# A change to a kernel

A Trainium2 kernel in Tile for eight cores. Each change is traced through the code before it is run; then its result is given, and at the end why.

## The inputs

From the reference program:

~~~python
D_MODEL = 2048
BATCH = 1
SEQ = 512
DEPTH = 1
N_META = 16
BLOCK_Q = 128
SB_HEADS = 8
SB_HEAD_DIM = 128
SB_WIDTH = SB_HEADS * SB_HEAD_DIM
DIFF_HEADS = 8
DIFF_QK_DIM = 64
DIFF_V_DIM = 2 * DIFF_QK_DIM
DIFF_QK_WIDTH = DIFF_HEADS * 2 * DIFF_QK_DIM
DIFF_WIDTH = DIFF_HEADS * DIFF_V_DIM
MIX_WIDTH = SB_WIDTH + DIFF_WIDTH
IN_SIZES = (SB_WIDTH, SB_WIDTH, SB_WIDTH, SB_WIDTH,
            DIFF_QK_WIDTH, DIFF_QK_WIDTH, DIFF_WIDTH, DIFF_WIDTH)
IN_WIDTH = 4 * SB_WIDTH + 2 * DIFF_QK_WIDTH + 2 * DIFF_WIDTH
ROPE_THETA = 500000.0
ROT_DIM = DIFF_QK_DIM // 4
RMS_EPS = 1e-6
SUBLN_EPS = 1e-5
kernel_name = "hybrid_stickbreak_diffattn_layer"
_drawn_inputs = setup_float32
def setup_float32(seed: int = 0) -> dict:
    key = jax.random.key(0)
    ks = jax.random.split(key, 13)
    f32 = jnp.float32
    x = jax.random.normal(ks[0], (BATCH, SEQ, D_MODEL), f32)
    meta = jax.random.normal(ks[1], (N_META, D_MODEL), f32)
    norm_w = 1.0 + 0.02 * jax.random.normal(ks[2], (DEPTH, D_MODEL), f32)
    w_in = jax.random.normal(ks[3], (DEPTH, D_MODEL, IN_WIDTH), f32) * D_MODEL ** -0.5
    q_norm_w = 1.0 + 0.02 * jax.random.normal(ks[4], (DEPTH, DIFF_QK_DIM), f32)
    k_norm_w = 1.0 + 0.02 * jax.random.normal(ks[5], (DEPTH, DIFF_QK_DIM), f32)
    lambda_q1 = 0.1 * jax.random.normal(ks[6], (DEPTH, DIFF_QK_DIM), f32)
    lambda_k1 = 0.1 * jax.random.normal(ks[7], (DEPTH, DIFF_QK_DIM), f32)
    lambda_q2 = 0.1 * jax.random.normal(ks[8], (DEPTH, DIFF_QK_DIM), f32)
    lambda_k2 = 0.1 * jax.random.normal(ks[9], (DEPTH, DIFF_QK_DIM), f32)
    subln_w = 1.0 + 0.02 * jax.random.normal(ks[10], (DEPTH, DIFF_V_DIM), f32)
    w_out = jax.random.normal(ks[11], (DEPTH, MIX_WIDTH, D_MODEL), f32) * MIX_WIDTH ** -0.5
    return {"x": x, "meta": meta, "norm_w": norm_w, "w_in": w_in,
            "q_norm_w": q_norm_w, "k_norm_w": k_norm_w,
            "lambda_q1": lambda_q1, "lambda_k1": lambda_k1,
            "lambda_q2": lambda_q2, "lambda_k2": lambda_k2,
            "subln_w": subln_w, "w_out": w_out}
def setup_float32(seed=0):
    import zlib
    import numpy as np
    out = dict(_drawn_inputs(seed))
    spreads = {}
    factors = {'norm_w': 3.761,
     'q_norm_w': 8.0,
     'k_norm_w': 8.0,
     'lambda_q1': 6.971,
     'lambda_k2': 8.0,
     'subln_w': 22.897}
    for name, (base, spread) in spreads.items():
        noise = np.random.default_rng([zlib.crc32(name.encode()), seed]).standard_normal(out[name].shape)
        drawn = base * np.exp(spread * noise) if base else spread * noise
        out[name] = __import__('jax').numpy.asarray(drawn.astype(out[name].dtype))
    for name, factor in factors.items():
        out[name] = (out[name] * factor).astype(out[name].dtype)
    return out
def setup_inputs():
    return {k: jnp.asarray(v).astype(jnp.bfloat16) for k, v in setup_float32(0).items()}
~~~

## The kernel

This version passes the check below.

~~~python
import math
from contextlib import ExitStack
import ml_dtypes
import numpy as np
from concourse import mybir
import concourse.bass as bass
from concourse.libnrt import PhysicalAddress, logical_to_physical_core_id, get_dma_mask_from_physical
AF = mybir.ActivationFunctionType
ALU = mybir.AluOpType
AX = mybir.AxisListType
BF = mybir.dt.bfloat16
FH = mybir.dt.float16
F32 = mybir.dt.float32
ORDER = """
D00 D01 C0 S00 S10 S20 S30 RB RB RB D10 KD DE0 D11 KD DE3 KD KS KS S21 DE1 DQ0 S01 S31 DQ0 DE2 DQ1 KD DW0 DW1 DQ0 S11 V20 SE2 DW3 SE3 DQ3 DQ3 SE1 SE0 DQ1 DW2 V10 DQ2 DQ3 DQ4 DQ1 V21 SS2 C1 KV DW4 DQ2 DQ2 SS2 DF0 VE2 C1 SS3 V00 TD0 SS3 SS1 DF3 DQ4 SS3 DF2 TD0 DF1 DQ4 TD3 SS2 V11 TD3 TD1 KV TD1 DF4 SS0 G20 SS2 SS3 SS0 SS1 TD2 Kd Kd TD2 V01 SD31 SD31 VE1 SD31 C1 G21 SS2 SS0 G30 SS3 GE2 SS0 SS1 SD30 KV VE0 SD30 G31 SS1 V30 KV SD30 W3 SD11 SD20 GE3 SD11 T30 V31 SD11 SS1 SD20 GE2 SD20 T30 SD21 GE3 VE3 T20 SD21 SD10 T31 G10 SD21 T20 T10 SD01 T31 PV3 SD10 SD10 W2 W1 T21 PV3 T21 SD01 G11 PV3 PV3 SD01 T10 SS0 T11 PV3 GE1 PV3 GE1 T11 SD00 SD00 SD00 PV2 PV3 PV3 T00 W0 PV1 PV2 PV3 PV2 G00 PV2 PV2 PV1 PV1 T00 PV1 PV1 T01 PV2 T01 PV1 G01 GE0 PV2 PV0 PV1 PV2 GE0 PV1 O30 PV2 PV0 PV0 O31 PV0 PV0 PV1 PV0 PV0 O31 O20 O21 PV0 O10 O11 O21 PV0 Y0 O00 O11 O01 O01 Y1
"""
def input_shard_spec():
    eight = ("core_a", "core_b", "hbm")
    return {"w_out": (None, None, eight), "x": (None, None, eight), "meta": (None, eight), "norm_w": (None, eight)}
def _consts():
    pos = np.arange(528, dtype=np.float64)
    inv = 500000.0 ** (-np.arange(0, 16, 2, dtype=np.float64) / 16)
    ang = pos[:, None] * inv[None, :]
    c, s = np.cos(ang), np.sin(ang)
    row = np.concatenate([c, c, -s, s], axis=1)
    tab = np.zeros((128, 5, 32), np.float32)
    for b in range(4):
        tab[:, b] = row[16 + 128 * b:16 + 128 * (b + 1)]
    tab[112:, 4] = row[:16]
    ident = np.eye(128, dtype=np.float32)
    q = np.arange(128)[:, None]
    k = np.arange(128)[None, :]
    m_sb = np.where(k < q, 0.0, 1.0).astype(np.float32)
    m_df = np.where(k <= q, 0.0, -1e30).astype(np.float32)
    cst = np.concatenate([ident, m_sb, m_df], axis=1)
    return tab.reshape(128, 160), cst.astype(ml_dtypes.bfloat16)
def kernel(tc, ins, outs):
    nc = tc.nc
    x, meta, w, wo, out = ins["x"], ins["meta"], ins["w_in"], ins["w_out"], outs[0]
    tab_np, cst_np = _consts()
    tab_d = nc.inline_tensor(tab_np)
    cst_d = nc.inline_tensor(cst_np)
    lam_init = 0.8 - 0.6 * math.exp(0.0)
    SEGS = [(4, 5), (0, 1), (2, 6), (3, 7)]
    with tc.sbuf_pool(name="sbuf", bufs=1) as pool, tc.sbuf_pool(name="work", bufs=2) as wk, \
            tc.psum_pool(name="pst", bufs=2) as pst, tc.psum_pool(name="psa", bufs=3) as psa, \
            tc.psum_pool(name="pss", bufs=1) as pss, tc.psum_pool(name="psm", bufs=1) as psm:
        pid = nc.sync.partition_id()
        xs = pool.tile([128, 4, 256], BF, name="xs")
        wt = pool.tile([128, 16, 8, 128], BF, name="wt")
        mt = pool.tile([128, 256], BF, name="mt")
        idt = pool.tile([128, 128], BF, name="idt")
        ident = idt[:]
        mk = pool.tile([128, 2, 528], BF, name="mk")
        idh = pool.tile([128, 128], FH, name="idh")
        tab = pool.tile([128, 5, 2, 16], F32, name="tab")
        nwb = pool.tile([128, 2], BF, name="nwb")
        wq = pool.tile([128, 2, 64], BF, name="wq")
        lv = pool.tile([128, 4, 64], BF, name="lv")
        sub = pool.tile([128, 1], BF, name="sub")
        subc = pool.tile([128, 1], F32, name="subc")
        Ss = [pool.tile([128, 17 + 128 * (b + 1)], F32, name=f"S{b}") for b in range(4)]
        wot = pool.tile([128, 16, 256], BF, name="wot")
        xv = x[0].rearrange("(b p) d -> p b d", p=128)
        wv = w[0].rearrange("(k p) (s c) -> p k s c", p=128, s=8)
        nc.scalar.dma_start(out=xs[:], in_=xv)
        nc.scalar.dma_start(out=ident, in_=cst_d[:, 0:128])
        nc.scalar.dma_start(out=nwb[:], in_=ins["norm_w"][0].rearrange("(j p) -> p j", p=128))
        nc.vector.memset(mt[:], 0.0)
        nc.scalar.dma_start(out=mt[112:128, :], in_=meta[:, :])
        def load_w(p, j):
            for g in SEGS[p]:
                nc.sync.dma_start(out=wt[:, j::2, g, :], in_=wv[:, j::2, g, bass.ds(pid * 128, 128)])
        def hold_w(p, j):
            for g in SEGS[p]:
                nc.gpsimd.memset(wt[0:1, j, g, 0:1], 0.0)
        mhalf = pool.tile([128, 8], F32, name="mhalf")
        half = pool.tile([128, 1], F32, name="half")
        nwT = pool.tile([128, 2], F32, name="nwT")
        xTm = pool.tile([128, 8, 32], FH, name="xTm")
        xm = [[pool.tile([128, 256], FH, name=f"xm{j}{h}") for h in range(2)] for j in range(2)]
        xmm = pool.tile([128, 2, 16], FH, name="xmm")
        xTp = [[pool.tile([128, 8, 256], FH, name=f"xTp{j}{h}") for h in range(2)] for j in range(2)]
        ssp = pool.tile([128, 5], F32, name="ssp")
        ssa = pool.tile([128, 8, 5], F32, name="ssa")
        mraw = pool.tile([128, 128], FH, name="mraw")
        mrawv = pool.tile([128, 2, 128], FH, name="mrawv")
        rrh = pool.tile([128, 5], FH, name="rrh")
        rrB = pool.tile([128, 512], F32, name="rrB")
        rrM = pool.tile([128, 16], F32, name="rrM")
        aws = [pool.tile([128, 240 + 128 * b + 16], BF, name=f"aw{b}") for b in range(4)]
        wws = [pool.tile([128, 240 + 128 * b + 16], BF, name=f"ww{b}") for b in range(4)]
        PARTS = {b: ((1, 2, 3, 4, 5, 6), (7,)) if b else ((1, 2), (3, 4, 5, 6), (7,)) for b in (3, 2, 1, 0)}
        yall = {b: [pool.tile([128, len(p), 256], BF, name=f"yall{b}{p[0]}") for p in PARTS[b]] for b in PARTS}
        ysem = {bp: 4 + i for i, bp in enumerate((b, p) for b in PARTS for p in PARTS[b])}
        qkB = [pool.tile([128, 2, 128], FH, name=f"qkB{b}") for b in range(5)]
        sbT = [[pool.tile([128, 256], FH, name=f"sbT{s}{h}") for h in range(2)] for s in range(2)]
        sbM = pool.tile([128, 16], FH, name="sbM")
        qkD = [pool.tile([128, 3, 128], FH, name=f"qkD{b}") for b in range(5)]
        raw = [pool.tile([128, 256], FH, name=f"raw{b}") for b in range(5)]
        rw = [pool.tile([128, 256], FH, name=f"rw{b}") for b in range(5)]
        wqk = pool.tile([128, 4, 64], BF, name="wqk")
        m4 = pool.tile([128, 8], F32, name="m4")
        m4e = pool.tile([128, 8], F32, name="m4e")
        vv = [pool.tile([128, 2, 128], BF, name=f"vv{b}") for b in range(5)]
        gss = [pool.tile([128, 4], F32, name=f"gss{b}") for b in range(5)]
        gse = [pool.tile([128, 4], F32, name=f"gse{b}") for b in range(5)]
        rst = [pool.tile([128, 4], F32, name=f"rst{b}") for b in range(5)]
        rr = pool.tile([128, 8], F32, name="rr")
        ms = pool.tile([128, 8], F32, name="ms")
        sst = pool.tile([128, 5], F32, name="sst")
        hr = pool.tile([128, 4], F32, name="hr")
        ls = pool.tile([128, 2], F32, name="ls")
        le = pool.tile([128, 2], F32, name="le")
        nlam = pool.tile([128, 1], F32, name="nlam")
        mps = psm.tile([128, 3, 16], F32, name="mps")
        acc1 = [psa.tile([128, 2, 256], F32, name="acc") for _ in range(2)]
        def wseg(k, p):
            a, b = SEGS[p]
            return wt[:, k, a:b + 1:(b - a), :]
        def xk(k, b):
            return xTp[k % 2][b // 2][:, k // 2, (b % 2) * 128:(b % 2 + 1) * 128]
        def xmk(k):
            return xTm[:, k // 2, (k % 2) * 16:(k % 2 + 1) * 16]
        ET = mybir.EngineType
        load_w(0, 0)
        order = ExitStack()
        order.enter_context(tc.manual_schedule(engines={ET.PE, ET.Activation, ET.DVE, ET.Pool, ET.SP}))
        warm = pool.tile([128, 512], BF, name="warm")
        nc.gpsimd.memset(warm[:], 0.0)
        wps = psa.tile([128, 512], F32, name="acc")
        def heat(n):
            for _ in range(n):
                nc.tensor.matmul(wps[:], warm[:, 0:128], warm[:], start=True, stop=True, skip_group_check=True)
        with tc.collective(replica_groups=[list(range(8))],
                           shared_outs=[t[:] for tt in xTp for t in tt] + [xTm[:], ssa[:]], sems=6) as cc:
            xsem = cc.sems
            def gather(i, dst, src):
                cc.remote_dma_broadcast_einops(dst, src, remote_sem=xsem[i], repeat="R p f -> S p R f")
                cc.wait_inc(xsem[i], 16, acquire=[dst])
            nc.scalar.preload_act_table_set("exp_and_others")
            nc.vector.tensor_copy(nwT[:], nwb[:])
            heat(4)
            for j in range(2):
                for h in range(2):
                    tp = pst.tile([128, 256], BF, name="tp")
                    for b in range(2):
                        nc.tensor.transpose(tp[:, b * 128:(b + 1) * 128], xs[:, 2 * h + b, j * 128:(j + 1) * 128], ident)
                    nc.vector.tensor_scalar_mul(xm[j][h][:], tp[:], nwT[:, j:j + 1])
            gather(0, xTp[0][0][:], xm[0][0][:])
            gather(1, xTp[0][1][:], xm[0][1][:])
            for b in range(4):
                jk = wk.tile([128, 256], BF, name="junka")
                nc.scalar.activation(jk[:], xs[:, b, :], AF.Square, accum_out=ssp[:, b:b + 1])
            jk = wk.tile([128, 256], BF, name="junka")
            nc.scalar.activation(jk[:], mt[:], AF.Square, accum_out=ssp[:, 4:5])
            tp = pst.tile([128, 2, 128], BF, name="tp")
            for j in range(2):
                nc.tensor.transpose(tp[:, j, :], mt[:, j * 128:(j + 1) * 128], ident)
            nc.vector.tensor_mul(xmm[:], tp[:, :, 112:128], nwT[:].unsqueeze(2).broadcast_to([128, 2, 16]))
            hold_w(1, 0)
            hold_w(0, 1)
            for tl in (mraw, mrawv):
                nc.gpsimd.memset(tl[:], 0.0)
            for b in range(4):
                nc.gpsimd.memset(qkD[b][0:64, 0, :], 0.0)
                nc.gpsimd.memset(qkD[b][64:128, 2, :], 0.0)
            nc.gpsimd.memset(mk[:, :, 0:400], 0.0)
            for tl in aws + wws:
                nc.gpsimd.memset(tl[:, 0:112], 0.0)
            for b in range(4):
                nc.gpsimd.memset(Ss[b][:, 16 + 128 * (b + 1):17 + 128 * (b + 1)], 1.0)
            gather(4, ssa[:], ssp[:])
            gather(5, xTm[:], xmm[:].rearrange("p j t -> p (j t)"))
            gather(2, xTp[1][0][:], xm[1][0][:])
            gather(3, xTp[1][1][:], xm[1][1][:])
            hold_w(1, 1)
            load_w(1, 0)
            load_w(0, 1)
            nc.sync.dma_start(out=wq[:, 0, :], in_=ins["q_norm_w"][0].partition_broadcast(128))
            nc.sync.dma_start(out=wq[:, 1, :], in_=ins["k_norm_w"][0].partition_broadcast(128))
            nc.sync.dma_start(out=tab[:].rearrange("p a b c -> p (a b c)"), in_=tab_d[:, :])
            load_w(1, 1)
            nc.sync.dma_start(out=mk[:, :, 400:528], in_=cst_d[:, 128:384].rearrange("p (s c) -> p s c", s=2))
            load_w(2, 0)
            for i, n in enumerate(["lambda_q1", "lambda_k1", "lambda_q2", "lambda_k2"]):
                nc.sync.dma_start(out=lv[:, i, :], in_=ins[n][0].partition_broadcast(128))
            nc.sync.dma_start(out=sub[:], in_=ins["subln_w"].rearrange("o p -> p o"))
            load_w(2, 1)
            load_w(3, 0)
            load_w(3, 1)
            nc.sync.dma_start(out=wot[:], in_=wo[0].rearrange("(t p) c -> p t c", p=128))
            for t_, v_ in ((mhalf, -0.5), (half, 0.5), (ms, 1.0)):
                nc.vector.memset(t_[:], v_)
            nc.vector.tensor_copy(idh[:], ident)
            nc.vector.tensor_reduce(sst[:], ssa[:].rearrange("p r c -> p c r"), AX.X, ALU.add)
            nc.vector.tensor_scalar(ms[:, 0:5], sst[:], 1.0 / 2048, 1e-6, ALU.mult, ALU.add)
            nc.gpsimd.tensor_tensor(rr[:, 0:5], ms[:, 0:5], mhalf[:, 0:5], ALU.pow)
            nc.vector.tensor_scalar_mul(m4[:], ms[:], 4.0 / 128)
            nc.vector.tensor_scalar_mul(m4e[:], ms[:], 4e-5)
            heat(5)
        acc = {}
        def proj(key, p, b, h):
            if h == 0:
                acc[key] = psa.tile([128, 256], F32, name="acc")
            for k in range(h, 16, 2):
                nc.tensor.matmul(acc[key][:], xk(k, b), wseg(k, p), start=(k == 0), stop=(k == 15))
        def D(j, h):
            for k in range(j, 16, 2):
                for b in (2 * h, 2 * h + 1):
                    nc.tensor.matmul(acc1[h][:, b % 2, :], xk(k, b), wseg(k, 0),
                                     start=(k == 0 and b % 2 == 0), stop=(k == 15), skip_group_check=True)
            yield
        def rope(v, b, n):
            t1 = wk.tile([128, n, 16], F32, name="t1")
            t2 = wk.tile([128, n, 2, 8], F32, name="t2")
            cb = tab[:, b, 0:1, :].broadcast_to([128, n, 16])
            sbt = tab[:, b, 1:2, :].broadcast_to([128, n, 16])
            nc.vector.tensor_mul(t1[:], v, cb)
            nc.vector.tensor_mul(t2[:], v.rearrange("p n (h e) -> p n h e", h=2)[:, :, ::-1, :],
                                 sbt.rearrange("p n (h e) -> p n h e", h=2))
            nc.vector.tensor_add(v, t1[:], t2[:].rearrange("p n h e -> p n (h e)"))
        def LO(b):
            return 0 if b < 4 else 2
        def DE(b):
            src = acc1[b // 2][:, b % 2, :]
            if b < 2:
                nc.scalar.activation(raw[b][:], src, AF.Copy, scale=rr[:, b:b + 1])
            else:
                nc.vector.tensor_scalar_mul(raw[b][:], src, rr[:, b:b + 1])
            yield
        def DQ(b):
            lo = LO(b)
            j = wk.tile([128, 256], F32, name="jg")
            nc.scalar.activation(j[:, lo * 64:], raw[b][:, lo * 64:], AF.Square)
            yield
            nc.vector.tensor_reduce(gss[b][:, lo:4], j[:, lo * 64:].rearrange("p (g d) -> p g d", d=64), AX.X, ALU.add)
            yield
            nc.gpsimd.tensor_scalar(gse[b][:, lo:4], gss[b][:, lo:4], 1.0 / 64, 1e-6, ALU.mult, ALU.add)
            nc.gpsimd.tensor_tensor(rst[b][:, lo:4], gse[b][:, lo:4], mhalf[:, lo:4], ALU.pow)
            yield
        def DW(b):
            lo = LO(b)
            nc.vector.tensor_mul(rw[b][:, lo * 64:], raw[b][:, lo * 64:],
                                 wqk[:, lo:4, :].rearrange("p g d -> p (g d)"))
            yield
        def DF(b):
            qkb = qkB[b][:].rearrange("p s (c d) -> p (s c) d", c=2)
            lo = LO(b)
            nc.vector.tensor_mul(qkb[:, lo:4, :], rw[b][:, lo * 64:].rearrange("p (g d) -> p g d", d=64),
                                 rst[b][:, lo:4].unsqueeze(2).broadcast_to([128, 4 - lo, 64]))
            rope(qkb[:, lo:4, 0:16], b, 4 - lo)
            yield
        def C0():
            nc.vector.tensor_scalar_mul(wqk[:, 0:2, :], wq[:, 0:1, :].broadcast_to([128, 2, 64]), 0.125)
            nc.vector.tensor_copy(wqk[:, 2:4, :], wq[:, 1:2, :].broadcast_to([128, 2, 64]))
            nc.vector.tensor_scalar_mul(hr[:], rr[:, 0:4], 0.5)
            yield
        def C1():
            nc.vector.tensor_scalar_mul(subc[:], sub[:], 1.0 - lam_init)
            lj = wk.tile([128, 2, 64], F32, name="lj")
            for i in range(2):
                nc.vector.scalar_tensor_tensor(lj[:, i, :], lv[:, 2 * i, :], 1.0, lv[:, 2 * i + 1, :], ALU.mult,
                                               ALU.mult, accum_out=ls[:, i:i + 1])
            yield
            nc.scalar.activation(le[:], ls[:], AF.Exp)
            yield
            nc.vector.tensor_sub(nlam[:], le[:, 1:2], le[:, 0:1])
            nc.vector.tensor_scalar_add(nlam[:], nlam[:], -lam_init)
            yield
        sacc = {}
        def RB():
            nc.vector.tensor_copy(rrh[:], rr[:, 0:5])
            yield
            tp = pst.tile([128, 512], F32, name="tp")
            for b in range(4):
                nc.tensor.matmul(tp[:, b * 128:(b + 1) * 128], rrh[:, b:b + 1].broadcast_to([128, 128]), idh[:],
                                 start=True, stop=True, skip_group_check=True)
            nc.tensor.matmul(mps[:, 2, :], rrh[:, 4:5].broadcast_to([128, 128]), idh[:, 112:128], start=True, stop=True,
                             skip_group_check=True)
            yield
            nc.scalar.copy(rrB[:], tp[:])
            nc.scalar.copy(rrM[:], mps[:, 2, :])
            yield
        def S(c, j):
            i, h = c // 2, c % 2
            if h == 0 and j == 0:
                sacc[i] = pss.tile([128, 2, 256], F32, name="sacc", offset=0) if i else \
                    psa.tile([128, 2, 256], F32, name="acc")
            for k in range(j, 16, 2):
                nc.tensor.matmul(sacc[i][:, h, :], wt[:, k, i, :], xTp[j][h][:, k // 2, :],
                                 start=(k == 0 and h == 0), stop=(k == 15), skip_group_check=True)
            yield
        def SE(c):
            i, h = c // 2, c % 2
            nc.vector.tensor_mul(sbT[i][h][:], sacc[i][:, h, :], rrB[:, h * 256:(h + 1) * 256])
            yield
        def TD(b):
            tp = pst.tile([128, 2, 128], FH, name="tp")
            for s in range(2):
                nc.tensor.transpose(tp[:, s, :], qkB[b][:, s, :], idh[:])
            yield
            nc.scalar.copy(qkD[b][:, 1, :], tp[:, 1, :])
            nc.scalar.copy(qkD[b][64:128, 0, :], tp[64:128, 0, :])
            nc.scalar.copy(qkD[b][0:64, 2, :], tp[0:64, 0, :])
            yield
        def KD():
            for k in range(16):
                nc.tensor.matmul(mps[:, 0, :], wt[:, k, 5, :], xmk(k), start=(k == 0), stop=(k == 15),
                                 skip_group_check=True)
            yield
            nc.vector.tensor_copy(mraw[:, 112:128], mps[:, 0, :])
            yield
            mnp = pst.tile([128, 128], FH, name="tp")
            nc.tensor.transpose(mnp[:], mraw[:], idh[:])
            yield
            nc.scalar.activation(raw[4][:, 128:256], mnp[:], AF.Copy, scale=rr[:, 4:5])
            yield
        def Kd():
            tp = pst.tile([128, 128], FH, name="tp")
            nc.tensor.transpose(tp[:], qkB[4][:, 1, :], idh[:])
            yield
            nc.scalar.copy(qkD[4][:, 1, 112:128], tp[:, 112:128])
            yield
        def KS():
            for k in range(16):
                nc.tensor.matmul(mps[:, 1, :], wt[:, k, 1, :], xmk(k), start=(k == 0), stop=(k == 15),
                                 skip_group_check=True)
            yield
            nc.vector.tensor_mul(sbM[:], mps[:, 1, :], rrM[:])
            yield
        def KV():
            mps2 = psm.tile([128, 3, 16], F32, name="mps")
            for s in (0, 1):
                for k in range(16):
                    nc.tensor.matmul(mps2[:, s, :], wt[:, k, SEGS[2][s], :], xmk(k), start=(k == 0),
                                     stop=(k == 15), skip_group_check=True)
            yield
            nc.vector.tensor_copy(mrawv[:, :, 112:128], mps2[:, 0:2, :])
            yield
            mnp = pst.tile([128, 2, 128], FH, name="tp")
            for s in range(2):
                nc.tensor.transpose(mnp[:, s, :], mrawv[:, s, :], idh[:])
            yield
            nc.scalar.activation(vv[0][:], mnp[:], AF.Copy, scale=rr[:, 4:5])
            yield
        def V(b, h):
            proj(("v", b), 2, b, h)
            yield
        def VE(b):
            nc.scalar.activation(vv[b + 1][:], acc[("v", b)][:].rearrange("p (s c) -> p s c", s=2), AF.Copy,
                                 scale=rr[:, b:b + 1])
            yield
        scn = [0]
        e5s, es, ss = {}, {}, {}
        def scores(b, lq, km, kf):
            n = 128 * (b + 1)
            if b == 3:
                sc = pss.tile([128, 1024], F32, name=f"scw{scn[0]}", offset=0)
                o = 496
            else:
                sc = pss.tile([128, 512], F32, name=f"sc{scn[0]}", offset=2048 * (scn[0] % 2))
                o = 0
            scn[0] += 1
            nc.tensor.matmul(sc[:, o:o + 16], lq, km, start=True, stop=(b == 3),
                             skip_group_check=True)
            for c in range(b + 1):
                nc.tensor.matmul(sc[:, o + 16 + c * 128:o + 144 + c * 128], lq, kf(c),
                                 start=(b == 3 and c == 0), stop=True, skip_group_check=True)
            return sc[:, o:o + 16 + n]
        def sbk(i, b):
            return sbT[i][b // 2][:, (b % 2) * 128:(b % 2 + 1) * 128]
        def SS(b):
            L = 16 + 128 * (b + 1)
            S_ = Ss[b]
            sc = scores(b, sbk(0, b), sbM[:], lambda c: sbk(1, c))
            yield
            t = wk.tile([128, 528], F32, name="t")
            nc.scalar.activation(t[:, 0:L], sc, AF.Tanh, scale=-0.5 / math.sqrt(128.0))
            yield
            kp = wk.tile([128, 528], F32, name="kp")
            nc.scalar.activation(kp[:, 0:L], t[:, 0:L], AF.Identity, scale=0.5, bias=half[:])
            yield
            nc.vector.tensor_tensor_scan(out=S_[:, 0:L][:, ::-1], data0=kp[:, 0:L][:, ::-1],
                                         data1=mk[:, 0, 528 - L:528][:, ::-1], initial=1.0,
                                         op0=ALU.mult, op1=ALU.max)
            yield
            nc.gpsimd.tensor_tensor(aws[b][:, 112:112 + L], S_[:, 1:L + 1], S_[:, 0:L], ALU.subtract)
            yield
        def SD(b, c):
            L = 16 + 128 * (b + 1)
            sc = scores(b, qkD[b][:, 2 - 2 * c, :], qkD[4][:, 1, 112:128], lambda i: qkD[i][:, 1, :])
            yield
            mx = wk.tile([128, 1], F32, name="mx")
            sm = wk.tile([128, 528], F32, name=f"sm{c}")
            nc.vector.tensor_tensor_reduce(sm[:, 0:L], sc, mk[:, 1, 528 - L:528], -1.0, 3e38, ALU.add, ALU.min, mx[:])
            yield
            e = es[b, c] = wk.tile([128, 528], BF, name=f"e{c}")
            s = ss[b, c] = wk.tile([128, 1], F32, name=f"s{c}")
            nc.scalar.activation(e[:, 0:L], sm[:, 0:L], AF.Exp, scale=-1.0, bias=mx[:], accum_out=s[:])
            yield
        def W(b):
            L = 16 + 128 * (b + 1)
            ri = wk.tile([128, 1], F32, name="ri")
            nc.vector.reciprocal(ri[:], ss[b, 1][:])
            cf = wk.tile([128, 1], F32, name="cf")
            nc.vector.scalar_tensor_tensor(cf[:], ss[b, 0][:], nlam[:], ri[:], ALU.mult, ALU.mult)
            e5 = e5s[b] = pool.tile([128, 1], F32, name=f"e5{b}")
            nc.vector.scalar_tensor_tensor(e5[:], ss[b, 0][:], m4e[:, b:b + 1], ss[b, 0][:], ALU.mult, ALU.mult)
            nc.vector.scalar_tensor_tensor(wws[b][:, 112:112 + L], es[b, 1][:, 0:L], cf[:], es[b, 0][:, 0:L],
                                           ALU.mult, ALU.add)
            yield
        gates = [pool.tile([128, 256], F32, name=f"gates{b}") for b in range(4)]
        mixT = [pool.tile([128, 256], BF, name=f"mixT{b}") for b in range(4)]
        mixall = [pool.tile([128, 8, 256], BF, name=f"mixall{b}") for b in range(4)]
        yb = [pool.tile([128, 256], BF, name=f"yb{b}") for b in range(4)]
        sTs, ys = {}, {}
        def G(b, h):
            proj(("g", b), 3, b, h)
            yield
        def GE(b):
            a = acc[("g", b)]
            tg = wk.tile([128, 256], F32, name="tg")
            nc.scalar.activation(tg[:], a[:], AF.Tanh, scale=hr[:, b:b + 1])
            yield
            nc.vector.scalar_tensor_tensor(gates[b][:], tg[:], 1.0, a[:], ALU.add, ALU.mult)
            yield
        def T(b, vi):
            src = (aws, wws)[vi][b]
            tp = pst.tile([128, 5, 128], BF, name="tp")
            sT = sTs[b, vi] = wk.tile([128, 5, 128], BF, name=f"sT{vi}")
            n = b + 2
            for c in range(n):
                nc.tensor.transpose(tp[:, c, :], src[:, c * 128:(c + 1) * 128], ident)
            yield
            if vi == 0:
                nc.vector.tensor_copy(sT[:, 0:n, :], tp[:, 0:n, :])
            else:
                nc.scalar.copy(sT[:, 0:n, :], tp[:, 0:n, :])
            yield
        def PV(b):
            n = b + 2
            o = psa.tile([128, 256], F32, name="acc")
            for vi in (1, 0):
                for c in range(n):
                    nc.tensor.matmul(o[:, vi * 128:(vi + 1) * 128], sTs[b, vi][:, c, :], vv[c][:, vi, :],
                                     start=(c == 0), stop=(c == n - 1))
            yield
            mix = wk.tile([128, 256], BF, name="mix")
            jo = wk.tile([128, 128], F32, name="jo")
            os_ = wk.tile([128, 1], F32, name="os")
            nc.scalar.activation(jo[:], o[:, 128:256], AF.Square, accum_out=os_[:])
            yield
            oe = wk.tile([128, 1], F32, name="oe")
            nc.vector.scalar_tensor_tensor(oe[:], os_[:], m4[:, b:b + 1], e5s[b][:], ALU.mult, ALU.add)
            yield
            ro = wk.tile([128, 1], F32, name="ro")
            nc.gpsimd.tensor_tensor(ro[:], oe[:], mhalf[:, 0:1], ALU.pow)
            yield
            nc.vector.scalar_tensor_tensor(mix[:, 0:128], o[:, 0:128], hr[:, b:b + 1], gates[b][:, 0:128],
                                           ALU.mult, ALU.mult)
            yield
            nc.vector.scalar_tensor_tensor(mix[:, 128:256], o[:, 128:256], ro[:], gates[b][:, 128:256],
                                           ALU.mult, ALU.mult)
            yield
            tp = pst.tile([128, 2, 128], BF, name="tp")
            for j in range(2):
                nc.tensor.transpose(tp[:, j, :], mix[:, j * 128:(j + 1) * 128], ident)
            yield
            nc.vector.tensor_copy(mixT[b][:, 0:128], tp[:, 0, :])
            nc.vector.tensor_scalar_mul(mixT[b][:, 128:256], tp[:, 1, :], subc[:])
            yield
            if b != 0:
                share(b)
            yield
        def share(b):
            cc.remote_dma_broadcast_einops(mixall[b][:], mixT[b][:], remote_sem=sems[b], repeat="R p f -> S p R f")
            cc.wait_inc(sems[b], 16, acquire=[mixall[b][:]])
        def Y(i):
            for arm in tc.SwitchCoreId(engines=[ET.Pool], n=128):
                rank = arm.logical % 8
                root = arm.logical - rank
                cores = [logical_to_physical_core_id(root + r, arm.node_id_4) for r in range(8)]
                pa = PhysicalAddress.from_phys(cores[0], node_id=arm.node_id_4)
                for b in ((3,), (2, 1, 0))[i]:
                    if rank == 0:
                        for p, t in zip(PARTS[b], yall[b]):
                            cc.wait_inc(sems[ysem[b, p]], sum(bin(get_dma_mask_from_physical(cores[r], cores[0])).count("1")
                                                              for r in p), acquire=[t[:]])
                    else:
                        (p, t), = [(p, t) for p, t in zip(PARTS[b], yall[b]) if rank in p]
                        cc.remote_dma(t[:, rank - p[0], :], yb[b][:], remote_sem=sems[ysem[b, p]], pid=pa.pnc,
                                      routing_id=pa.rid,
                                      dma_engine_mask=get_dma_mask_from_physical(int(arm) % 128, cores[0]))
                if i == 0:
                    share(0)
            yield
        def O(b, h):
            if h == 0:
                ys[b] = psa.tile([128, 256], F32, name="acc")
            for i in range(h * 8, h * 8 + 8):
                j, r = i // 8, i % 8
                nc.tensor.matmul(ys[b][:], mixall[b][:, r, j * 128:(j + 1) * 128], wot[:, j * 8 + r, :],
                                 start=(i == 0), stop=(i == 15))
            yield
            if h == 1:
                nc.vector.tensor_add(yb[b][:], ys[b][:], xs[:, b, :])
                nc.scalar.dma_start(out=out[0, b * 128:(b + 1) * 128, 0:256], in_=yb[b][:])
                yield
        units = {f.__name__: f for f in (D, DE, DQ, DW, DF, C0, C1, RB, S, SE, TD, KD, Kd, KS, KV, V, VE, SS, SD, W, G, GE,
                                         T, PV, O, Y)}
        live = {}
        def emit(text):
            for word in text.split():
                if word not in live:
                    name = word.rstrip("0123456789") if word not in units else word
                    live[word] = units[name](*map(int, word[len(name):]))
                next(live[word], None)
        with tc.collective(replica_groups=[list(range(8))],
                           shared_outs=[t[:] for t in sum(yall.values(), mixall)], sems=13) as cc:
            sems = cc.sems
            heat(3)
            emit(ORDER)
        order.close()
        with tc.If(pid == 0):
            for b in (3, 2, 1, 0):
                for p, t in zip(PARTS[b], yall[b]):
                    nc.sync.dma_start(out=out[0, b * 128:(b + 1) * 128, p[0] * 256:(p[-1] + 1) * 256],
                                      in_=t[:].rearrange("p r c -> p (r c)"))
~~~

## The check

Each version is built for the chip and then run in the instruction-level simulator with its race detector on. The run must end, and the outputs must be finite and agree with the reference within bounds. A version can fail by a data race, a semaphore race, a deadlock, NaN or inf, wrong values, a read of memory that it has not written, or a refusal by the build. The simulator fills memory that was never written with NaN and refuses most reads of bytes that still belong to an earlier tile. Tile gives a tile its slot at its first write; tiles of one tag take their slots in the order in which the code first writes them, while other ready work may be reordered; a deadlock over slots is found when the kernel is built. The race detector takes semaphore waits and drains, with what follows from them, as order. Queue order serves between TensorE's matmuls and transposes, except in the row-tile case below; on another engine it does not order a compute instruction's write after an earlier compute instruction's read, whatever the distance. It also counts as data races, when nothing orders them, two engines on one PSUM bank and 32-partition quadrant, reads included; two matmuls from different row tiles of one tiling mode into one bank and quadrant; and two Pool instructions in which different Q7 cores both read or both write the same 16 partitions, the cores being counted from each operand's start partition. A wait on an engine's compute instruction covers its earlier compute instructions. Most reads of SBUF or PSUM bytes last written under another tensor's name are refused, padding included.

## Change 1, to the kernel above

~~~diff
--- before.py
+++ after.py
@@ -12,7 +12,7 @@
 FH = mybir.dt.float16
 F32 = mybir.dt.float32
 ORDER = """
-D00 D01 C0 S00 S10 S20 S30 RB RB RB D10 KD DE0 D11 KD DE3 KD KS KS S21 DE1 DQ0 S01 S31 DQ0 DE2 DQ1 KD DW0 DW1 DQ0 S11 V20 SE2 DW3 SE3 DQ3 DQ3 SE1 SE0 DQ1 DW2 V10 DQ2 DQ3 DQ4 DQ1 V21 SS2 C1 KV DW4 DQ2 DQ2 SS2 DF0 VE2 C1 SS3 V00 TD0 SS3 SS1 DF3 DQ4 SS3 DF2 TD0 DF1 DQ4 TD3 SS2 V11 TD3 TD1 KV TD1 DF4 SS0 G20 SS2 SS3 SS0 SS1 TD2 Kd Kd TD2 V01 SD31 SD31 VE1 SD31 C1 G21 SS2 SS0 G30 SS3 GE2 SS0 SS1 SD30 KV VE0 SD30 G31 SS1 V30 KV SD30 W3 SD11 SD20 GE3 SD11 T30 V31 SD11 SS1 SD20 GE2 SD20 T30 SD21 GE3 VE3 T20 SD21 SD10 T31 G10 SD21 T20 T10 SD01 T31 PV3 SD10 SD10 W2 W1 T21 PV3 T21 SD01 G11 PV3 PV3 SD01 T10 SS0 T11 PV3 GE1 PV3 GE1 T11 SD00 SD00 SD00 PV2 PV3 PV3 T00 W0 PV1 PV2 PV3 PV2 G00 PV2 PV2 PV1 PV1 T00 PV1 PV1 T01 PV2 T01 PV1 G01 GE0 PV2 PV0 PV1 PV2 GE0 PV1 O30 PV2 PV0 PV0 O31 PV0 PV0 PV1 PV0 PV0 O31 O20 O21 PV0 O10 O11 O21 PV0 Y0 O00 O11 O01 O01 Y1
+D00 D01 C0 S00 S10 S20 S30 RB RB RB D10 KD DE0 D11 KD DE3 KD KS KS S21 DE1 DQ0 S01 S31 DQ0 DE2 DQ1 KD DW0 DW1 DQ0 S11 V20 SE2 DW3 SE3 DQ3 DQ3 SE1 SE0 DQ1 DW2 V10 DQ2 DQ3 DQ4 DQ1 V21 SS2 C1 KV DW4 DQ2 DQ2 SS2 DF0 VE2 C1 SS3 V00 TD0 SS3 SS1 DF3 DQ4 SS3 DF2 TD0 DF1 DQ4 TD3 SS2 V11 TD3 TD1 KV TD1 DF4 SS0 SS2 SS3 SS0 SS1 TD2 Kd Kd TD2 V01 SD31 SD31 VE1 G10 SD31 C1 SS2 SS0 SS3 SS0 SS1 SD30 KV VE0 G11 GE1 G30 GE1 G31 GE1 SD30 SS1 V30 GE3 GE3 KV SD30 W3 SD11 SD20 SD11 T30 V31 SD11 SS1 SD20 SD20 T30 SD21 VE3 T20 SD21 SD10 T31 SD21 T20 T10 SD01 T31 G00 G20 TM3 TM3 PV3 SD10 SD10 W2 W1 T21 PV3 T21 G01 G21 GE0 GE2 GE0 SD01 PV3 PV3 SD01 T10 SS0 T11 PV3 PV3 T11 SD00 SD00 SD00 TM2 TM2 PV2 GE2 GE0 PV3 PV3 T00 W0 TM1 TM1 PV1 PV2 PV3 PV2 PV2 PV2 PV1 PV1 T00 PV1 PV1 T01 PV2 T01 PV1 PV2 TM0 TM0 PV0 PV1 PV2 PV1 O30 PV2 PV0 PV0 O31 PV0 PV0 PV1 PV0 PV0 O31 O20 O21 PV0 O10 O11 O21 PV0 Y0 O00 O11 O01 O01 Y1
 """
 def input_shard_spec():
     eight = ("core_a", "core_b", "hbm")
@@ -51,7 +51,7 @@
         mt = pool.tile([128, 256], BF, name="mt")
         idt = pool.tile([128, 128], BF, name="idt")
         ident = idt[:]
-        mk = pool.tile([128, 2, 528], BF, name="mk")
+        mk = pool.tile([128, 2, 544], BF, name="mk")
         idh = pool.tile([128, 128], FH, name="idh")
         tab = pool.tile([128, 5, 2, 16], F32, name="tab")
         nwb = pool.tile([128, 2], BF, name="nwb")
@@ -84,12 +84,11 @@
         ssp = pool.tile([128, 5], F32, name="ssp")
         ssa = pool.tile([128, 8, 5], F32, name="ssa")
         mraw = pool.tile([128, 128], FH, name="mraw")
-        mrawv = pool.tile([128, 2, 128], FH, name="mrawv")
+        mrawv = pool.tile([128, 2, 2, 16], FH, name="mrawv")
         rrh = pool.tile([128, 5], FH, name="rrh")
         rrB = pool.tile([128, 512], F32, name="rrB")
         rrM = pool.tile([128, 16], F32, name="rrM")
-        aws = [pool.tile([128, 240 + 128 * b + 16], BF, name=f"aw{b}") for b in range(4)]
-        wws = [pool.tile([128, 240 + 128 * b + 16], BF, name=f"ww{b}") for b in range(4)]
+        aw = [pool.tile([128, 288 + 256 * b], BF, name=f"aw{b}") for b in range(4)]
         PARTS = {b: ((1, 2, 3, 4, 5, 6), (7,)) if b else ((1, 2), (3, 4, 5, 6), (7,)) for b in (3, 2, 1, 0)}
         yall = {b: [pool.tile([128, len(p), 256], BF, name=f"yall{b}{p[0]}") for p in PARTS[b]] for b in PARTS}
         ysem = {bp: 4 + i for i, bp in enumerate((b, p) for b in PARTS for p in PARTS[b])}
@@ -102,7 +101,8 @@
         wqk = pool.tile([128, 4, 64], BF, name="wqk")
         m4 = pool.tile([128, 8], F32, name="m4")
         m4e = pool.tile([128, 8], F32, name="m4e")
-        vv = [pool.tile([128, 2, 128], BF, name=f"vv{b}") for b in range(5)]
+        vv = [pool.tile([128, 2, 128], BF, name=f"vv{b}") for b in range(4)]
+        vm = pool.tile([32, 2, 128], BF, name="vm")
         gss = [pool.tile([128, 4], F32, name=f"gss{b}") for b in range(5)]
         gse = [pool.tile([128, 4], F32, name=f"gse{b}") for b in range(5)]
         rst = [pool.tile([128, 4], F32, name=f"rst{b}") for b in range(5)]
@@ -166,8 +166,7 @@
                 nc.gpsimd.memset(qkD[b][0:64, 0, :], 0.0)
                 nc.gpsimd.memset(qkD[b][64:128, 2, :], 0.0)
             nc.gpsimd.memset(mk[:, :, 0:400], 0.0)
-            for tl in aws + wws:
-                nc.gpsimd.memset(tl[:, 0:112], 0.0)
+            nc.gpsimd.memset(mk[:, 1, 528:544], 0.0)
             for b in range(4):
                 nc.gpsimd.memset(Ss[b][:, 16 + 128 * (b + 1):17 + 128 * (b + 1)], 1.0)
             gather(4, ssa[:], ssp[:])
@@ -336,36 +335,37 @@
                     nc.tensor.matmul(mps2[:, s, :], wt[:, k, SEGS[2][s], :], xmk(k), start=(k == 0),
                                      stop=(k == 15), skip_group_check=True)
             yield
-            nc.vector.tensor_copy(mrawv[:, :, 112:128], mps2[:, 0:2, :])
-            yield
-            mnp = pst.tile([128, 2, 128], FH, name="tp")
-            for s in range(2):
-                nc.tensor.transpose(mnp[:, s, :], mrawv[:, s, :], idh[:])
-            yield
-            nc.scalar.activation(vv[0][:], mnp[:], AF.Copy, scale=rr[:, 4:5])
+            for i in (0, 1):
+                nc.vector.tensor_mul(mrawv[:, i, 1 - i, :], mps2[:, i, :], rrM[:])
+            yield
+            mnp = pst.tile([32, 2, 128], FH, name="tp")
+            for i in range(2):
+                nc.tensor.transpose(mnp[:, i, :], mrawv[:, i].rearrange("p s t -> p (s t)"), idh[:])
+            yield
+            nc.scalar.copy(vm[:], mnp[:])
             yield
         def V(b, h):
             proj(("v", b), 2, b, h)
             yield
         def VE(b):
-            nc.scalar.activation(vv[b + 1][:], acc[("v", b)][:].rearrange("p (s c) -> p s c", s=2), AF.Copy,
+            nc.scalar.activation(vv[b][:], acc[("v", b)][:].rearrange("p (s c) -> p s c", s=2), AF.Copy,
                                  scale=rr[:, b:b + 1])
             yield
         scn = [0]
         e5s, es, ss = {}, {}, {}
-        def scores(b, lq, km, kf):
+        def scores(b, lq, km, kf, last):
             n = 128 * (b + 1)
             if b == 3:
                 sc = pss.tile([128, 1024], F32, name=f"scw{scn[0]}", offset=0)
-                o = 496
+                o = 0 if last else 496
             else:
                 sc = pss.tile([128, 512], F32, name=f"sc{scn[0]}", offset=2048 * (scn[0] % 2))
                 o = 0
             scn[0] += 1
-            nc.tensor.matmul(sc[:, o:o + 16], lq, km, start=True, stop=(b == 3),
-                             skip_group_check=True)
+            om, ok = (o + n, o) if last else (o, o + 16)
+            nc.tensor.matmul(sc[:, om:om + 16], lq, km, start=True, stop=(b == 3), skip_group_check=True)
             for c in range(b + 1):
-                nc.tensor.matmul(sc[:, o + 16 + c * 128:o + 144 + c * 128], lq, kf(c),
+                nc.tensor.matmul(sc[:, ok + c * 128:ok + c * 128 + 128], lq, kf(c),
                                  start=(b == 3 and c == 0), stop=True, skip_group_check=True)
             return sc[:, o:o + 16 + n]
         def sbk(i, b):
@@ -373,7 +373,7 @@
         def SS(b):
             L = 16 + 128 * (b + 1)
             S_ = Ss[b]
-            sc = scores(b, sbk(0, b), sbM[:], lambda c: sbk(1, c))
+            sc = scores(b, sbk(0, b), sbM[:], lambda c: sbk(1, c), False)
             yield
             t = wk.tile([128, 528], F32, name="t")
             nc.scalar.activation(t[:, 0:L], sc, AF.Tanh, scale=-0.5 / math.sqrt(128.0))
@@ -385,15 +385,15 @@
                                          data1=mk[:, 0, 528 - L:528][:, ::-1], initial=1.0,
                                          op0=ALU.mult, op1=ALU.max)
             yield
-            nc.gpsimd.tensor_tensor(aws[b][:, 112:112 + L], S_[:, 1:L + 1], S_[:, 0:L], ALU.subtract)
+            nc.gpsimd.tensor_tensor(aw[b][:, L:2 * L], S_[:, 1:L + 1], S_[:, 0:L], ALU.subtract)
             yield
         def SD(b, c):
             L = 16 + 128 * (b + 1)
-            sc = scores(b, qkD[b][:, 2 - 2 * c, :], qkD[4][:, 1, 112:128], lambda i: qkD[i][:, 1, :])
+            sc = scores(b, qkD[b][:, 2 - 2 * c, :], qkD[4][:, 1, 112:128], lambda i: qkD[i][:, 1, :], True)
             yield
             mx = wk.tile([128, 1], F32, name="mx")
             sm = wk.tile([128, 528], F32, name=f"sm{c}")
-            nc.vector.tensor_tensor_reduce(sm[:, 0:L], sc, mk[:, 1, 528 - L:528], -1.0, 3e38, ALU.add, ALU.min, mx[:])
+            nc.vector.tensor_tensor_reduce(sm[:, 0:L], sc, mk[:, 1, 544 - L:544], -1.0, 3e38, ALU.add, ALU.min, mx[:])
             yield
             e = es[b, c] = wk.tile([128, 528], BF, name=f"e{c}")
             s = ss[b, c] = wk.tile([128, 1], F32, name=f"s{c}")
@@ -407,46 +407,77 @@
             nc.vector.scalar_tensor_tensor(cf[:], ss[b, 0][:], nlam[:], ri[:], ALU.mult, ALU.mult)
             e5 = e5s[b] = pool.tile([128, 1], F32, name=f"e5{b}")
             nc.vector.scalar_tensor_tensor(e5[:], ss[b, 0][:], m4e[:, b:b + 1], ss[b, 0][:], ALU.mult, ALU.mult)
-            nc.vector.scalar_tensor_tensor(wws[b][:, 112:112 + L], es[b, 1][:, 0:L], cf[:], es[b, 0][:, 0:L],
+            nc.vector.scalar_tensor_tensor(aw[b][:, 0:L], es[b, 1][:, 0:L], cf[:], es[b, 0][:, 0:L],
                                            ALU.mult, ALU.add)
             yield
-        gates = [pool.tile([128, 256], F32, name=f"gates{b}") for b in range(4)]
+        gates = [pool.tile([128, 256], F32, name=f"gates{i}") for i in range(4)]
         mixT = [pool.tile([128, 256], BF, name=f"mixT{b}") for b in range(4)]
         mixall = [pool.tile([128, 8, 256], BF, name=f"mixall{b}") for b in range(4)]
         yb = [pool.tile([128, 256], BF, name=f"yb{b}") for b in range(4)]
-        sTs, ys = {}, {}
-        def G(b, h):
-            proj(("g", b), 3, b, h)
-            yield
-        def GE(b):
-            a = acc[("g", b)]
+        sTs, sTm, ys = {}, {}, {}
+        def G(i, j):
+            h = i % 2
+            if j == 0:
+                acc["g", i] = psa.tile([128, 256], F32, name="acc")
+            a = acc["g", i]
+            for k in range(j, 16, 2):
+                if i < 2:
+                    nc.tensor.matmul(a[:], wt[:, k, 3, :], xTp[j][h][:, k // 2, :], start=(k == 0), stop=(k == 15))
+                else:
+                    for b in range(2):
+                        nc.tensor.matmul(a[:, b * 128:(b + 1) * 128], xk(k, 2 * h + b), wt[:, k, 7, :],
+                                         start=(k == 0 and b == 0), stop=(k == 15), skip_group_check=True)
+            yield
+        def GE(i):
+            h = i % 2
+            a = acc["g", i]
             tg = wk.tile([128, 256], F32, name="tg")
-            nc.scalar.activation(tg[:], a[:], AF.Tanh, scale=hr[:, b:b + 1])
-            yield
-            nc.vector.scalar_tensor_tensor(gates[b][:], tg[:], 1.0, a[:], ALU.add, ALU.mult)
+            if i < 2:
+                gp = wk.tile([128, 256], F32, name="gp")
+                nc.vector.tensor_mul(gp[:], a[:], rrB[:, h * 256:(h + 1) * 256])
+                yield
+                nc.scalar.activation(tg[:], gp[:], AF.Tanh, scale=0.5)
+                a = gp
+            else:
+                for b in range(2):
+                    cols = slice(b * 128, (b + 1) * 128)
+                    nc.scalar.activation(tg[:, cols], a[:, cols], AF.Tanh, scale=hr[:, 2 * h + b:2 * h + b + 1])
+            yield
+            nc.vector.scalar_tensor_tensor(gates[i][:], tg[:], 1.0, a[:], ALU.add, ALU.mult)
             yield
         def T(b, vi):
-            src = (aws, wws)[vi][b]
-            tp = pst.tile([128, 5, 128], BF, name="tp")
-            sT = sTs[b, vi] = wk.tile([128, 5, 128], BF, name=f"sT{vi}")
-            n = b + 2
+            tp = pst.tile([128, 4, 128], BF, name="tp")
+            sT = sTs[b, vi] = wk.tile([128, 4, 128], BF, name=f"sT{vi}")
+            n = b + 1
+            o = 0 if vi else 32 + 128 * n
             for c in range(n):
-                nc.tensor.transpose(tp[:, c, :], src[:, c * 128:(c + 1) * 128], ident)
+                nc.tensor.transpose(tp[:, c, :], aw[b][:, o + c * 128:o + 128 + c * 128], ident)
             yield
             if vi == 0:
                 nc.vector.tensor_copy(sT[:, 0:n, :], tp[:, 0:n, :])
             else:
                 nc.scalar.copy(sT[:, 0:n, :], tp[:, 0:n, :])
             yield
+        def TM(b):
+            tp = pst.tile([32, 128], BF, name="tp")
+            sT = sTm[b] = wk.tile([32, 128], BF, name="sTm")
+            nc.tensor.transpose(tp[:], aw[b][:, 128 * (b + 1):128 * (b + 1) + 32], ident)
+            yield
+            nc.scalar.copy(sT[:], tp[:])
+            yield
         def PV(b):
-            n = b + 2
+            n = b + 1
             o = psa.tile([128, 256], F32, name="acc")
-            for vi in (1, 0):
-                for c in range(n):
-                    nc.tensor.matmul(o[:, vi * 128:(vi + 1) * 128], sTs[b, vi][:, c, :], vv[c][:, vi, :],
-                                     start=(c == 0), stop=(c == n - 1))
-            yield
-            mix = wk.tile([128, 256], BF, name="mix")
+            for c in range(n):
+                nc.tensor.matmul(o[:, 128:256], sTs[b, 1][:, c, :], vv[c][:, 1, :], start=(c == 0), stop=False,
+                                 skip_group_check=True)
+            nc.tensor.matmul(o[:, 128:256], sTm[b][:], vm[:, 1, :], start=False, stop=True, skip_group_check=True)
+            for c in range(n):
+                nc.tensor.matmul(o[:, 0:128], vv[c][:, 0, :], sTs[b, 0][:, c, :], start=False, stop=False,
+                                 skip_group_check=True)
+            nc.tensor.matmul(o[:, 0:128], vm[:, 0, :], sTm[b][:], start=False, stop=True, skip_group_check=True)
+            yield
+            mix = wk.tile([128, 128], BF, name="mix")
             jo = wk.tile([128, 128], F32, name="jo")
             os_ = wk.tile([128, 1], F32, name="os")
             nc.scalar.activation(jo[:], o[:, 128:256], AF.Square, accum_out=os_[:])
@@ -457,18 +488,15 @@
             ro = wk.tile([128, 1], F32, name="ro")
             nc.gpsimd.tensor_tensor(ro[:], oe[:], mhalf[:, 0:1], ALU.pow)
             yield
-            nc.vector.scalar_tensor_tensor(mix[:, 0:128], o[:, 0:128], hr[:, b:b + 1], gates[b][:, 0:128],
-                                           ALU.mult, ALU.mult)
-            yield
-            nc.vector.scalar_tensor_tensor(mix[:, 128:256], o[:, 128:256], ro[:], gates[b][:, 128:256],
-                                           ALU.mult, ALU.mult)
-            yield
-            tp = pst.tile([128, 2, 128], BF, name="tp")
-            for j in range(2):
-                nc.tensor.transpose(tp[:, j, :], mix[:, j * 128:(j + 1) * 128], ident)
-            yield
-            nc.vector.tensor_copy(mixT[b][:, 0:128], tp[:, 0, :])
-            nc.vector.tensor_scalar_mul(mixT[b][:, 128:256], tp[:, 1, :], subc[:])
+            h, cols = b // 2, slice(b % 2 * 128, b % 2 * 128 + 128)
+            nc.vector.scalar_tensor_tensor(mixT[b][:, 0:128], o[:, 0:128], 0.5, gates[h][:, cols], ALU.mult, ALU.mult)
+            yield
+            nc.vector.scalar_tensor_tensor(mix[:], o[:, 128:256], ro[:], gates[2 + h][:, cols], ALU.mult, ALU.mult)
+            yield
+            tp = pst.tile([128, 128], BF, name="tp")
+            nc.tensor.transpose(tp[:], mix[:], ident)
+            yield
+            nc.vector.tensor_scalar_mul(mixT[b][:, 128:256], tp[:], subc[:])
             yield
             if b != 0:
                 share(b)
@@ -508,7 +536,7 @@
                 nc.scalar.dma_start(out=out[0, b * 128:(b + 1) * 128, 0:256], in_=yb[b][:])
                 yield
         units = {f.__name__: f for f in (D, DE, DQ, DW, DF, C0, C1, RB, S, SE, TD, KD, Kd, KS, KV, V, VE, SS, SD, W, G, GE,
-                                         T, PV, O, Y)}
+                                         T, TM, PV, O, Y)}
         live = {}
         def emit(text):
             for word in text.split():
~~~

### Trace

1. The hunks in order.
 - ORDER: G and GE words move and get a new meaning; TM words appear.
 - `mk` grows to 544 columns, with a memset of `mk[:, 1, 528:544]`.
 - `mrawv` becomes [128,2,2,16].
 - `aws`/`wws` merge into `aw`, and their pad memsets go.
 - `vv` drops to four tiles; `vm` [32,2,128] is new.
 - KV scales before its transpose; VE writes `vv[b]`.
 - `scores` gains `last`; SS and SD follow, and W writes `aw`.
 - G/GE are redone per half; T shrinks; TM is new.
 - PV accumulates differently and produces the stick-breaking half transposed.

2. Do the `aw` offsets tile exactly? L = 16+128(b+1), so 2L = 288+256b, the tile width. W writes 0:L, with meta last; SS writes L:2L, with meta first. For b=3, L=528: T vi=1 reads 0:512, TM reads 512:544, T vi=0 starts at 32+512=544 and ends at 1056. For b=0, L=144: 0:128, 128:160, 160:288. No pad is read, so the removed memsets had nothing left to cover.

3. Do TM rows match `vm` rows? After the transpose, rows 0..15 are diff meta weights and rows 16..31 stick-breaking meta weights. KV writes `mrawv[:, i, 1 - i, :]`: i=0 (segment 2, stick-breaking) lands in columns 16..31, and i=1 (segment 6, diff) in 0..15. The other 16 columns are zero from `nc.gpsimd.memset(tl[:], 0.0)`, which still covers `mrawv`. So `vm[:,1,:]` cancels the stick-breaking rows and `vm[:,0,:]` the diff rows. The product matches.

4. The KV scale: `mps2` holds channels by meta tokens, so a per-token factor runs along columns, and `rrM` has that layout. It is written in RB's third step, before KV's second. One PSUM input on VectorE is legal. `transpose` takes [128,32] to [32,128]; the tile fits.

5. Scores with `last`. For b=3, o=0: meta at 512:528 in the second bank with start, keys at 0:512 in the first, c=0 with start. Each bank is cleared once. For b=2: meta at 384:400 with start clears the bank, then keys without start find clear bits and overwrite, as the Trainium skill (PSUM) states. The mask slice `544 - L:544` gives zeros, then the triangle at 400:528, then zeros at 528:544 from the new memset. The slot-0 columns 528:544 are never read, since SS stops at 528.

6. PV's accumulation: could the transposed half add onto stale data? The first matmul into `o[:, 128:256]` has start at c=0 and clears the whole bank over four quadrants. The later `start=False` into columns 0:128 finds clear bits, overwrites, and accumulates from then on. No other group starts there. `TM` transposes write only their own `tp`.

7. The K=32 matmuls enter a bank that K=128 matmuls also write. Is that a row-tile conflict? Both operands start at partition 0, and every K=32 matmul sits in row tile 0. The check names different row tiles of one tiling mode; these share starting rows, and no second row tile of that mode exists. The accumulation stays in TensorE queue order.

8. Gate algebra. For i<2 the output is channels by 256 tokens; `gp = a*rrB`, tanh(0.5·gp), times gp, and PV multiplies by 0.5: the old hr·a·(1+tanh). `vv[c][:,0,:]` as the stationary operand gives channels by queries, the same layout, so `mixT[b][:, 0:128]` needs no transpose. For i≥2, hr scales each 128 columns, and `ro` carries the rest as before. The start on k=0, b=0 alone covers both halves of the bank.

9. Do producers precede consumers in ORDER? GE1 has three words and GE3 two, all before PV3's fifth. GE0's third and GE2's second precede PV1's first. TM3 follows W3; TM2 follows W2; TM1 follows W1 and SS1's fifth; TM0 follows W0 and SS0's fifth. Each PV has nine words; share(3), share(2) and share(1) come on the ninth, after `mixT` is full at the eighth, and PV0's eighth precedes Y0.

10. `acc` slots, three. V2, V1, V0, G1, G3, V3, G0, G2, PV3, PV2, PV1, PV0 in first-write order. At G1, V2 and V0 are the possible occupants with V1 released by VE1. At PV3: G0, G2, PV3. At PV2, GE0's first step has read G0 into `gp`; at PV1, GE2's second step has released G2; at PV0, PV3's sixth step is past. Every waited-for read is emitted earlier.

11. `tp` slots, two. T10 stays live from its first word past TM3 and T21. T31 is copied before TM3 takes its slot, and TM3 is copied before T21 takes it; a free pool holds at most two. A strictly rotating ring would make T21 wait for T10's copy, emitted after GE0 on VectorE: a cycle. Tile hands out slots from a free pool, so this closes. Later: T00 with TM1, PV2's transpose with TM0, then PV1's with PV2's; two at most.

12. `work` tags: `sT0`, `sT1` and `sTm` third writes (T10, T11, TM1) follow PV3's first word, and fourth ones PV2's. `tg`: GE2 writes before GE0, both of two slots, with GE1 and GE3 finished. `mix` holds PV2 and PV1 together, PV3's being transposed. `e1` for SD01 follows W2 and W1. `gp` never exceeds two.

13. Score tiles keep their call order, so their alternating offsets stay: SD20 at 2048, SD21 at 0 after SD11's read, SD10 at 2048 after SD20's, SD01 at 0 after SD21's.

14. Bank sharing of readers: ScalarE squares `o[:,128:256]` while VectorE later reads `o[:,0:128]`; Tile orders same-bank pairs, and VectorE's step 3 needs `os_` anyway. Space: `gp` and `sTm` add about 2.5 KiB, while `aw`, `sT`, `mix` and `mrawv` save more.

15. Nothing found survives. The riskiest new access is the unstarted write to `o[:, 0:128]`, closed by the bank-wide clear of the c=0 matmul in the other half; slot hand-out around T10 is the remaining doubt. The forecast is a pass.

Verdict before the run: it passes the check (chance of passing: 85 in 100).

### Result

The version passed the check.

## Why change 1 passed

A near version deadlocked:

~~~text
concourse.bass_interp.DeadlockException: Deadlock detected!
Tile acc_752 (needed by I-753, InstMatmult from kernel.py::428) is waiting for a slot of tag 'acc' (without tag= or offset=, a tile's tag is its name) of pool 'psa' (bufs=3); all of that tag's slots are held by acc_579, acc_666, acc_743.
If the tiles on a line above must be live at the same time, raise bufs= for their tag or give some of them another tag.
Core 0, ins I-754, InstMatmult from kernel.py::428 deadlocked waiting for instruction I-753, InstMatmult from kernel.py::428 to start in instruction I-754
[cut]
~~~

From that version to this one:

~~~diff
--- before.py
+++ after.py
@@ -13,5 +13,5 @@
 F32 = mybir.dt.float32
 ORDER = """
-D00 D01 C0 S00 S10 S20 S30 RB RB RB D10 KD DE0 D11 KD DE3 KD KS KS S21 DE1 DQ0 S01 S31 DQ0 DE2 DQ1 KD DW0 DW1 DQ0 S11 V20 SE2 DW3 SE3 DQ3 DQ3 SE1 SE0 DQ1 DW2 V10 DQ2 DQ3 DQ4 DQ1 V21 SS2 C1 KV DW4 DQ2 DQ2 SS2 DF0 VE2 C1 SS3 V00 TD0 SS3 SS1 DF3 DQ4 SS3 DF2 TD0 DF1 DQ4 TD3 SS2 V11 TD3 TD1 KV TD1 DF4 SS0 G10 G30 SS2 SS3 SS0 SS1 TD2 Kd Kd TD2 V01 SD31 G11 SD31 VE1 SD31 C1 SS2 SS0 SS3 SS0 SS1 SD30 GE1 G31 GE3 GE1 KV VE0 SD30 SS1 V30 GE3 GE1 KV SD30 W3 SD11 SD20 SD11 T30 V31 SD11 SS1 SD20 SD20 T30 SD21 VE3 T20 SD21 SD10 T31 SD21 T20 T10 SD01 T31 G00 G20 TM3 TM3 PV3 SD10 SD10 W2 W1 T21 PV3 T21 G01 G21 GE0 GE2 GE0 SD01 PV3 PV3 SD01 T10 SS0 T11 PV3 PV3 T11 SD00 SD00 SD00 TM2 TM2 PV2 GE2 GE0 PV3 PV3 T00 W0 TM1 TM1 PV1 PV2 PV3 PV2 PV2 PV2 PV1 PV1 T00 PV1 PV1 T01 PV2 T01 PV1 PV2 TM0 TM0 PV0 PV1 PV2 PV1 O30 PV2 PV0 PV0 O31 PV0 PV0 PV1 PV0 PV0 O31 O20 O21 PV0 O10 O11 O21 PV0 Y0 O00 O11 O01 O01 Y1
+D00 D01 C0 S00 S10 S20 S30 RB RB RB D10 KD DE0 D11 KD DE3 KD KS KS S21 DE1 DQ0 S01 S31 DQ0 DE2 DQ1 KD DW0 DW1 DQ0 S11 V20 SE2 DW3 SE3 DQ3 DQ3 SE1 SE0 DQ1 DW2 V10 DQ2 DQ3 DQ4 DQ1 V21 SS2 C1 KV DW4 DQ2 DQ2 SS2 DF0 VE2 C1 SS3 V00 TD0 SS3 SS1 DF3 DQ4 SS3 DF2 TD0 DF1 DQ4 TD3 SS2 V11 TD3 TD1 KV TD1 DF4 SS0 SS2 SS3 SS0 SS1 TD2 Kd Kd TD2 V01 SD31 SD31 VE1 G10 SD31 C1 SS2 SS0 SS3 SS0 SS1 SD30 KV VE0 G11 GE1 G30 GE1 G31 GE1 SD30 SS1 V30 GE3 GE3 KV SD30 W3 SD11 SD20 SD11 T30 V31 SD11 SS1 SD20 SD20 T30 SD21 VE3 T20 SD21 SD10 T31 SD21 T20 T10 SD01 T31 G00 G20 TM3 TM3 PV3 SD10 SD10 W2 W1 T21 PV3 T21 G01 G21 GE0 GE2 GE0 SD01 PV3 PV3 SD01 T10 SS0 T11 PV3 PV3 T11 SD00 SD00 SD00 TM2 TM2 PV2 GE2 GE0 PV3 PV3 T00 W0 TM1 TM1 PV1 PV2 PV3 PV2 PV2 PV2 PV1 PV1 T00 PV1 PV1 T01 PV2 T01 PV1 PV2 TM0 TM0 PV0 PV1 PV2 PV1 O30 PV2 PV0 PV0 O31 PV0 PV0 PV1 PV0 PV0 O31 O20 O21 PV0 O10 O11 O21 PV0 Y0 O00 O11 O01 O01 Y1
 """
 def input_shard_spec():
~~~

`acc` has three slots in `psa`, and under `manual_schedule` each engine keeps the order of ORDER. The tight place is the first write of G30. Its predecessors are V2, V1, V0 and G1. VE2 stands well before, so V2 is free. This version writes `VE1 G10` and then `VE0 G11 GE1 G30`: when G30 asks for a slot, the readers of both V1 and V0 are queued ahead of it, none behind it on a blocked engine.

The near version had `SS0 G10 G30 SS2 SS3 SS0 SS1 TD2 Kd Kd TD2 V01 SD31 G11 SD31 VE1`. G10 took the last free slot while V1 and V0 stayed live, so G30 needed VE1, VE0 or GE1. On ScalarE, VE1 stands behind the copies of Kd and TD2, whose transposes stand behind G30 on TensorE; VE0 also needs V01, and GE1 needs G11, both later on TensorE. That is a cycle.

The message fits: `acc_752` waits, held by `acc_579, acc_666, acc_743`. By the count of names these are V1, V0 and G1: the gap from 743 to 752 is one name plus G10's eight matmuls. That all three slots are held comes from the message; which reads would free one, and their order, come from the code. Being a build deadlock, it gave no program.

On a chip. No chip run of this version is shown, and a pass in the simulator leaves that open.

The trace in hindsight. The forecast was right. Step 10 decided it: it listed the first writes of `acc` from V2 to PV0 in the true order and set G1, PV2, PV1 and PV0 against a releasing reader; the four tiles of O, which come last, it left out. One claim there is false: "At G1, V2 and V0 are the possible occupants with V1 released by VE1". VE2 precedes V00, long before G10, so only V0 can still be held by an unissued reader there. Step 10 also gave G30, the place that broke in the near version, no line of its own; the general sentence that every waited-for read is emitted earlier covers it correctly. The doubt of step 11, a rotating ring for `tp` that would stall T21 behind T10, is settled for this build by the pass.

To carry over. When words of a fixed per-engine order move, list for each first write of a shared tag the live tiles, and check that some releasing reader does not sit behind work that the waiting engine has yet to issue.
